# A change to a kernel

A Trainium2 kernel in raw Bass. Each change is traced through the code before it is run; then its result is given, and at the end why.

## The inputs

From the reference program:

~~~python
D_MODEL = 1024
BATCH = 1
SEQ = 512
DEPTH = 1
CHUNK = 64
Q_BLOCK = 128
N_HEADS = 8
QK_NOPE_DIM = 64
QK_ROPE_DIM = 32
V_HEAD_DIM = 64
Q_LORA_RANK = 512
KV_LORA_RANK = 256
MLA_WIDTH = N_HEADS * V_HEAD_DIM
ROPE_THETA = 10000.0
POOL_WINDOWS = (2, 4, 8, 16)
N_POOL_GROUPS = len(POOL_WINDOWS)
POOL_WIDTH = D_MODEL // 2
POOL_GROUP_DIM = POOL_WIDTH // N_POOL_GROUPS
MIX_WIDTH = MLA_WIDTH + POOL_WIDTH
IN_COLS = Q_LORA_RANK + KV_LORA_RANK + QK_ROPE_DIM + POOL_WIDTH
D_FF = 2816
LN_EPS = 1e-5
RMS_EPS = 1e-6
N_SUBLAYERS = 3
ALPHA = (2.0 * DEPTH) ** 0.25
BETA = (8.0 * DEPTH) ** -0.25
kernel_name = "hybrid_mla_multiscale_pool_macaron_deepnorm_adaln"
_drawn_inputs = setup_inputs
def setup_inputs(seed: int = 0) -> dict:
    key = jax.random.key(seed)
    ks = jax.random.split(key, 24)
    f32 = jnp.float32
    def nrm(k, shape, scale):
        return jax.random.normal(k, shape, f32) * scale
    x = jax.random.normal(ks[0], (BATCH, SEQ, D_MODEL), f32)
    c = jax.random.normal(ks[1], (BATCH, D_MODEL), f32)
    offsets = jax.random.randint(ks[2], (BATCH, 1), 0, 1024, dtype=jnp.int32)
    positions = offsets + jnp.arange(SEQ, dtype=jnp.int32)[None, :]
    return {
        'x': x,
        'c': c,
        'positions': positions,
        'ln_in_g': 1.0 + nrm(ks[3], (D_MODEL,), 0.02),
        'ln_in_b': nrm(ks[4], (D_MODEL,), 0.02),
        'w_ada': nrm(ks[5], (DEPTH, D_MODEL, N_SUBLAYERS * 3 * D_MODEL), 0.5 * D_MODEL ** -0.5),
        'b_ada': nrm(ks[6], (DEPTH, N_SUBLAYERS * 3 * D_MODEL), 0.02),
        'ffn1_w_in': nrm(ks[7], (DEPTH, D_MODEL, 2 * D_FF), D_MODEL ** -0.5),
        'ffn1_w_out': nrm(ks[8], (DEPTH, D_FF, D_MODEL), BETA * D_FF ** -0.5),
        'w_in': nrm(ks[9], (DEPTH, D_MODEL, IN_COLS), D_MODEL ** -0.5),
        'q_norm_g': 1.0 + nrm(ks[10], (DEPTH, Q_LORA_RANK), 0.02),
        'kv_norm_g': 1.0 + nrm(ks[11], (DEPTH, KV_LORA_RANK), 0.02),
        'w_uq': nrm(ks[12], (DEPTH, Q_LORA_RANK, N_HEADS * (QK_NOPE_DIM + QK_ROPE_DIM)), Q_LORA_RANK ** -0.5),
        'w_ukv': nrm(ks[13], (DEPTH, KV_LORA_RANK, N_HEADS * (QK_NOPE_DIM + V_HEAD_DIM)), KV_LORA_RANK ** -0.5),
        'pool_w': nrm(ks[14], (DEPTH, N_POOL_GROUPS, POOL_GROUP_DIM, POOL_GROUP_DIM), POOL_GROUP_DIM ** -0.5),
        'pool_b': nrm(ks[15], (DEPTH, N_POOL_GROUPS, POOL_GROUP_DIM), 0.02),
        'pool_scale': 1.0 + nrm(ks[16], (DEPTH, POOL_WIDTH), 0.02),
        'w_out': nrm(ks[17], (DEPTH, MIX_WIDTH, D_MODEL), BETA * MIX_WIDTH ** -0.5),
        'ffn2_w_in': nrm(ks[18], (DEPTH, D_MODEL, 2 * D_FF), D_MODEL ** -0.5),
        'ffn2_w_out': nrm(ks[19], (DEPTH, D_FF, D_MODEL), BETA * D_FF ** -0.5),
        'post_ln_g': 1.0 + nrm(ks[20], (DEPTH, N_SUBLAYERS, D_MODEL), 0.02),
        'post_ln_b': nrm(ks[21], (DEPTH, N_SUBLAYERS, D_MODEL), 0.02),
    }
def setup_inputs(seed=0):
    import zlib
    import numpy as np
    out = dict(_drawn_inputs(seed))
    spreads = {}
    factors = {'ln_in_g': 3.003,
     'ln_in_b': 2.864,
     'b_ada': 5.94,
     'q_norm_g': 8.0,
     'kv_norm_g': 8.0,
     'w_uq': 5.049,
     'pool_b': 8.0,
     'pool_scale': 8.0}
    for name, (base, spread) in spreads.items():
        noise = np.random.default_rng([zlib.crc32(name.encode()), seed]).standard_normal(out[name].shape)
        drawn = base * np.exp(spread * noise) if base else spread * noise
        out[name] = __import__('jax').numpy.asarray(drawn.astype(out[name].dtype))
    for name, factor in factors.items():
        out[name] = (out[name] * factor).astype(out[name].dtype)
    return out
~~~

## The kernel

This version passes the check below. Parts that the changes do not touch are left out, as marked.

~~~python
import math
from contextlib import ExitStack
import numpy as np
import concourse.bass as bass
from concourse import mybir
P = 128
TOK = 512
D = 1024
KD = D // P
D_FF = 2816
FT = D_FF // P
HEADS, NOPE, ROPE, VDIM = 8, 64, 32, 64
QR, KVR = 512, 256
KQ, KKV = QR // P, KVR // P
WINDOWS = (2, 4, 8, 16)
# ... lines 16 to 19 left out
ALPHA = 2.0 ** 0.25
LN_EPS, RMS_EPS = 1e-5, 1e-6
SUM_EPS = LN_EPS / ALPHA ** 2
# ... lines 23 to 26 left out
LEAD = 3
# ... lines 28 to 36 left out
DOWN = DPM * KD
# ... lines 38 to 43 left out
MX = F1_DOWN + DOWN
U_KNOPE = MX + N_PROJ
# ... lines 46 to 48 left out
F2 = MX + MIX
F2_DOWN = F2 + UP
UNITS = F2_DOWN + DOWN
S_UQ0 = U_UQ
FILL = ["q2", "q3", "q4", "q5", "p0", "p1", "q6", "q7", "p2", "p3"]
FILL_STEP = [3 * i // 2 for i in range(2 * len(FILL))]
# ... lines 55 to 61 stand in the diff
STEPS = HEADS * (TOK // P)
LAST_K = FT - 8 * (DPM - 1)
C_LNG = 0
C_LNB = C_LNG + 4 * KD
C_BADA = C_LNB + 4 * KD
# ... lines 67 to 71 left out
C_SIGN = C_FREQ + 1
C_RCNT = C_SIGN + 1
C_ID = C_RCNT + PADW
COLS = C_ID + P
# ... lines 76 to 78 left out
POOLED = [sum(d + 1 + 3 for d in range(g + 1)) for g in range(NPG)]
# ... lines 80 to 142 left out
def build(nc, xT, wunits, ada_w, c_rows, pos_rows, cols_dram, pool_w, outT):
    F32, F32R, BF16, I32 = (mybir.dt.float32, mybir.dt.float32r, mybir.dt.bfloat16, mybir.dt.int32)
    ALU, ACT, AX = mybir.AluOpType, mybir.ActivationFunctionType, mybir.AxisListType
    ADD, SUB, MUL = ALU.add, ALU.subtract, ALU.mult
    with ExitStack() as ctx:
        def sb(name, shape, dt=F32, where=ctx):
            return where.enter_context(nc.sbuf_tensor(name, shape, dt))
        def sem(name):
            return ctx.enter_context(nc.semaphore(name))
        cols = sb("cols", [P, COLS])
# ... lines 153 to 170 left out
        y0 = sb("y0", [P, TOK])
        tmp = sb("tmp", [P, TOK])
        rstd = sb("rstd", [P, TOK])
        shift = sb("shift", [P, TOK])
# ... lines 175 to 189 left out
        ident = cols[:, C_ID:C_ID + P]
# ... lines 191 to 239 left out
        pos_i = shift[:].bitcast(I32)
        ang, turns, k1, k2, r1, r2, r3 = (s_sum[:], q_sum[:], tmp[:], rstd[:], sq[:, 0, :],
                                          sq[:, 1, :], y0[:])
        bank = [ctx.enter_context(nc.psum_tensor(f"bank{b}", [P, TOK], F32)) for b in range(8)]
        Y0 = 4
        MEAN, SQR = (6, 6, 2, 6), (7, 7, 3, 7)
        S_BANK, T_BANK, PV_BANK, FILL_BANK = (0, 1), (2, 3), 4, (5, 6, 7)
        POOL_BANK = (7, 6, 4, 7)
        SHIFT_BANK = FILL_BANK[FILL.index("p0") % 3]
        OUT_BANK = [FILL_BANK[(len(FILL) + m) % 3] for m in range(3)] + [0, 1, 4]
# ... lines 250 to 255 stand in the diff
        def open_h(p, k):
            if p == 1:
                return h_hi[:, k, :], h_lo[:, k, :]
# ... lines 259 to 292 left out
        s_st = [None] + [sem(f"stats_done{p}") for p in range(1, 4)]
        s_rq = [None] + [sem(f"root_act{p}") for p in range(1, 4)]
        s_rv = [None] + [sem(f"root_dve{p}") for p in range(1, 4)]
        s_nx = [None] + [sem(f"normal_steps{p}") for p in range(1, 4)]
        s_hf = [sem(f"h_full{p}") for p in range(4)]
        s_hh = [sem(f"h_hi_done{p}") for p in range(4)]
# ... lines 299 to 323 left out
        s_win = sem("window_sums")
        s_ph, s_pl = sem("pool_hi"), sem("pool_lo")
        s_s, s_mask, s_max = sem("scores_done"), sem("scores_masked"), sem("row_max_done")
        s_exp = sem("exp_done")
# ... lines 328 to 333 stand in the diff
        T_KN = N_PROJ
        T_V = T_KN + HEADS // 2
        T_Q = T_V + QB
        T_END = T_Q + 2
# ... lines 338 to 340 left out
        def emptied(eng, t):
            if "a" in BY[t]:
                eng.wait_ge(s_eva, sum(EVA[:t + 1]))
            if "d" in BY[t]:
                eng.wait_ge(s_evd, sum(EVD[:t + 1]))
        def group_ready(eng, t):
            if t < T_V:
                at = (s_grp, t - T_KN + 1) if t < T_V - 1 else (s_used, U_KNOPE + 1)
            elif t < T_Q:
# ... lines 350 to 371 left out
        def _(sp):
            sp.dma_start(cols[:], cols_dram).then_inc(s_cols, 16)
# ... lines 374 to 377 left out
            sp.dma_start(c_act[:], c_rows).then_inc(s_c, 16)
            def unit(n):
                slot, width = n % RAWS, unit_width(n)
                if n >= RAWS:
                    sp.wait_ge(s_lo, n - RAWS + 1)
# ... lines 383 to 385 left out
                sp.dma_start(dst, source(n, wunits)).then_inc(s_raw[slot], 16)
            def ada(a):
                if a >= 2:
                    sp.wait_ge(s_adadone, ADA_FIRST + a - 1)
                sp.dma_start(ada_ring[:, a % 2, :], ada_w[ADA_FIRST + a]).then_inc(s_ada[a % 2], 16)
            for k in range(KD):
                if k < RAWS:
                    unit(k)
                for i, t in enumerate((KD + k, k)):
                    a = 2 * k + i
                    if a >= FIRST_RING:
                        sp.wait_ge(s_adadone, a - FIRST_RING + 1)
                    sp.dma_start(ada_first[:, a % FIRST_RING, :], ada_w[t])\
# ... lines 399 to 403 left out
            sp.dma_start(pos_i, pos_rows).then_inc(s_pos, 16)
# ... lines 405 to 411 left out
            for n in range(split_next(F1, EARLY + RING_TILES - 3) + RAWS + 1, MX + RAWS + LEAD):
                unit(n)
            sp.wait_ge(s_adadone, ADA)
            sp.wait_ge(s_used, MX)
            sp.dma_start(poolw[:], pool_w).then_inc(s_poolw, 16)
            for n in range(MX + RAWS + LEAD, MX + N_PROJ + RAWS + LEAD):
                unit(n)
            sp.wait_ge(s_krp, 3)
            sp.wait_ge(s_used, MX + N_PROJ)
            for r in (NOPE, NOPE + ROPE):
                sp.dma_start(K[r:r + ROPE, :, :],
# ... lines 423 to 433 stand in the diff
        def _(pe):
            mm = nc.tensor.matmul
            def mm3(out, lhs, rhs, first, last):
                (lh, ll), (rh, rl) = lhs, rhs
                mm(out, lh, rh, start=first, stop=False)
                mm(out, lh, rl, start=False, stop=False)
                return mm(out, ll, rh, start=False, stop=last)
# ... lines 441 to 444 left out
            def whole_unit(n, out, p=0):
                for k in range(KD):
                    if p and n in (MX + OPEN, F2 + OPEN):
# ... lines 448 to 450 left out
            def up(base, f, t):
                for j in range(2):
# ... lines 453 to 456 left out
                    elif j == 0 and t == 3:
                        pe.wait_ge(s_un[2], OPEN)
                    elif j == 0 and t == 4:
                        pe.wait_ge(s_prod[f], 1)
                    elif j == 1 and t == 2:
                        pe.wait_ge(s_wc, 2)
                    whole_unit(n, bank[up_bank(f, t) + j][:], 2 if f else 0)
            def transpose_x(k):
                if k >= 2:
                    pe.wait_ge(s_tfree, k - 1)
                for t in range(QB):
                    last = nc.tensor.transpose(bank[6 + k % 2][:, t * P:(t + 1) * P],
                                               x_tok[:, t, k * P:(k + 1) * P], ident)
                last.then_inc(s_tp, 1)
            def early_units():
# ... lines 472 to 483 left out
                for k in range(KD - 1):
# ... lines 485 to 496 left out
                    pe.wait_ge(s_hh[0], k + 1)
# ... lines 498 to 505 left out
            def shift_mean(p):
                pe.wait_ge(s_e[p], 1)
                mm(bank[MEAN[p]][:], ones_t[:], x[:, 0, :], start=True, stop=True).then_inc(s_cm[p], 1)
# ... lines 509 to 512 left out
            def stats_mean(p):
                pe.wait_ge(s_e[p], KD)
                mm(bank[MEAN[p]][:], ones_d[:], x[:, KD - 1, :], start=False, stop=True).then_inc(s_st[p], 1)
            def stats_square(p):
                pe.wait_ge(s_sq[p], KD)
                mm(bank[SQR[p]][:], ones_d[:], sq[:, (KD - 1) % 2, :], start=False, stop=True)\
                    .then_inc(s_st[p], 1)
# ... lines 520 to 537 left out
            def opening(p, base):
                if p == 2:
                    pe.wait_ge(s_e[2], SPLIT_TILES)
                for j in range(OPEN):
                    pe.wait_ge(s_lo, base + j + 1)
                    for k in range(KD):
                        if j == 0:
# ... lines 545 to 549 left out
                            elif k == 4:
                                stats_square(p)
                            elif k == KD - 1:
# ... lines 553 to 572 left out
                            stats_begin(p)
                        last = mm3(y, w(n, kk * P), rhs(k), k == 0,
                                   j == per - 1 and kk == k_last - 1)
                    last.then_inc(s_used, 1)
# ... lines 577 to 582 stand in the diff
                    for t in range(EARLY // 2, FT):
                        up(base, f, t)
                else:
                    opening(p, base)
                    for t in range(OPEN // 2, FT):
                        up(base, f, t)
                def ready(k):
                    if k % 8 == 0 and k < 16:
                        return s_al[f], k + 8
                    return (s_al[f], k + 1) if k >= 16 else None
# ... lines 593 to 598 stand in the diff
                if g == 0:
                    pe.wait_ge(s_poolw, 16)
                    pe.wait_ge(s_full, KKV + KQ)
                if g == NPG - 1:
                    pe.wait_ge(s_ps, 1)
                pe.wait_ge(s_win, POOLED[g])
                mm(bank[POOL_BANK[g]][:], poolw[:, g * P:(g + 1) * P], u[:, g, PADW:], start=True, stop=True)\
                    .then_inc(s_pg, 1)
            opening(1, MX)
            for t in range(OPEN, N_PROJ):
                pe.wait_ge(s_lo, MX + t + 1)
# ... lines 610 to 613 left out
                whole_unit(MX + t, bank[mix_bank(t)][:], 1)
                if t == 5:
                    pe.wait_ge(s_un[1], OPEN)
                    pe.wait_ge(s_msum, 1)
                    mm(bank[6][:], ones_t[:], s_sum[:], start=True, stop=True).then_inc(s_mst, 1)
                if t == 8:
                    pe.wait_ge(s_msum, KQ)
                    mm(bank[7][:], ones_t[:], q_sum[:], start=True, stop=True).then_inc(s_mst, 1)
# ... lines 622 to 733 left out
            for step in range(STEPS + QB):
# ... lines 735 to 738 left out
                if step == SHIFT_STEP:
                    pe.wait_ge(s_pr, 1)
                    mm(bank[SHIFT_BANK][:], ones_t[:], x[:, 0, :], start=True, stop=True).then_inc(s_cm[2], 1)
                if 0 <= step - 3 < STEPS:
                    transpose_probs(step - 3)
                if step in FILL_STEP:
                    fill(*divmod(FILL_STEP.index(step), 2))
# ... lines 746 to 755 left out
        def act_hi(act, n):
# ... lines 757 to 760 left out
            nc.scalar.activation(parts(n, 0, width)[0], raw[:, slot, 0:width], ACT.Copy)\
                .then_inc(s_hi, 1)
        def dve_lo(dve, n):
# ... lines 764 to 766 left out
            nc.vector.tensor_tensor(lo, raw[:, slot, 0:width], hi.bitcast(F32), SUB).then_inc(s_lo, 1)
        @block.scalar
        def _(act):
            fn = nc.scalar.activation
            def root(p, mean_at, split=None):
                act.wait_ge(s_st[p], mean_at)
                fn(tmp[:], bank[MEAN[p]][:], ACT.Square).then_inc(s_rq[p], 1)
                fn(shift[:], bank[MEAN[p]][:], ACT.Copy).then_inc(s_mc, 1)
                if split is not None:
                    act_hi(act, split)
                act.wait_ge(s_rv[p], 1)
# ... lines 778 to 783 stand in the diff
            def h_split(p, base):
                for m in range(KD):
                    act.wait_ge(s_nx[p], m + 1)
                    if m >= 2:
                        act.wait_ge(s_hl[p], m - 1)
                    fn(act_t[:, m % 2, :], x[:, m, :], ACT.Identity, scale=G[:, p, m:m + 1],
                       bias=B[:, p, m:m + 1]).then_inc(s_hf[p], 1)
                    act.wait_ge(s_hf[p], m + 1)
                    fn(norm_h(p, m)[0], act_t[:, m % 2, :], ACT.Copy).then_inc(s_hh[p], 1)
                    if m == 1:
                        act.wait_ge(s_r, p)
                        fn(s_sum[0:4, :], bank[SUM_BANK[p]][0:4, :], ACT.Copy).then_inc(s_rc, 1)
                    if m == 2:
                        act_hi(act, base + 1 + LEAD)
                    if m == 5:
                        act_hi(act, base + 2 + LEAD)
            def plain_high(p, m):
# ... lines 801 to 804 left out
                fn(open_h(p, m)[0], x[:, m, :], ACT.Identity, scale=G[:, p, m:m + 1]).then_inc(s_uh[p], 1)
            def square(p, m):
                if m == 0:
                    return
                if m == 1:
                    act.wait_ge(s_e[2] if p == 2 else s_xs[p], 1)
                    fn(q_sum[:], x[:, 0, :], ACT.Square).then_inc(s_sq[p], 1)
# ... lines 812 to 814 left out
                fn(sq[:, m % 2, :], x[:, m, :], ACT.Square).then_inc(s_sq[p], 1)
            def rope_tables():
# ... lines 817 to 819 left out
                fn(rope_t[64:96, :], rope_t[64:96, :], ACT.Sin, scale=-1.0,
                   bias=halfpi[64:96, :]).then_inc(s_ropet, 1)
                fn(rope_t[96:128, :], r1[96:128, :], ACT.Sin,
                   scale=cols[96:128, C_SIGN:C_SIGN + 1]).then_inc(s_ropet, 1)
            def up(base, f, a_hi):
                for t in range(FT + 1):
                    if t < FT and split_next(base, 2 * t) is not None and (f == 0 or t >= 2):
                        act_hi(act, split_next(base, 2 * t))
                    if t >= 1:
                        act.wait_ge(s_prod[f], t)
                        fn(a_hi[:, t - 1, :], act_t[:, (t - 1) % 2, :], ACT.Copy).then_inc(s_ah[f], 1)
# ... lines 831 to 834 left out
                    elif t < FT:
# ... lines 836 to 844 left out
            def ffn(base, f, p, a_hi):
                up(base, f, a_hi)
                for m in range(KD):
                    for j in range(DPM):
                        n = base + UP + DPM * m + j + LEAD
                        if j == DPM - 1 and m < KD - 1:
                            square(p, m)
                            if f == 0 and m == 1:
                                plain_high(p, 0)
                            if f == 0 and m >= 1:
# ... lines 855 to 865 stand in the diff
            def normal(t, i):
                fn(x_tok[:, t, i * TOK:(i + 1) * TOK], bank[TOKEN_BANK[i][t]][:], ACT.Identity,
                   scale=trstd[:, t:t + 1], bias=tshift[:, t:t + 1]).then_inc(s_xna, 1)
            def affine(k):
                act.wait_ge(s_tp, k + 1)
                fn(x[:, k, :], bank[6 + k % 2][:], ACT.Identity, scale=cols[:, C_LNG + k:C_LNG + k + 1],
                   bias=cols[:, C_LNB + k:C_LNB + k + 1]).then_inc(s_tfree, 1)
# ... lines 873 to 877 left out
            for k in range(KD):
# ... lines 879 to 882 left out
                fn(act_t[:, k % 2, :], x[:, k, :], ACT.Identity, scale=first_col[:, k, 0:1],
                   bias=first_col[:, k, 1:2]).then_inc(s_hf[0], 1)
                act.wait_ge(s_hf[0], k + 1)
                fn(h_hi[:, k, :], act_t[:, k % 2, :], ACT.Copy).then_inc(s_hh[0], 1)
# ... lines 887 to 894 left out
            h_split(1, MX)
            def opened(t, dst, sq_dst):
                act.wait_ge(s_un[1], t + 1)
                fn(sq_dst, dst, ACT.Square, bias=wb(MX + t))
                fn(dst, dst, ACT.Identity, bias=wb(MX + t)).then_inc(s_eva, 1)
            def latent(t, dst, sq_dst):
                act.wait_ge(s_used, MX + t + 1)
                fn(dst, bank[mix_bank(t)][:], ACT.Copy)
                fn(sq_dst, bank[mix_bank(t)][:], ACT.Square).then_inc(s_eva, 1)
                act_hi(act, MX + t + LEAD)
            def rms_root(which):
                act.wait_ge(s_mv, 4 * which + 1)
                fn(y0[:], var[:], ACT.Ln).then_inc(s_ma, 1)
                act.wait_ge(s_ma, 2 * which + 1)
                fn(y0[:], y0[:], ACT.Exp, scale=-0.5).then_inc(s_ma, 1)
# ... lines 910 to 917 left out
            for j in range(KKV):
                act.wait_ge(s_full, j + 1)
                fn(ckvn_hi[:, j, :], ckv[:, j, 0:TOK], ACT.Copy).then_inc(s_lh, 1)
# ... lines 921 to 925 left out
            for j in range(KQ):
                act.wait_ge(s_full, KKV + j + 1)
                fn(cqn_hi[:, j, :], cq[:, j, :], ACT.Copy).then_inc(s_lh, 1)
            act_hi(act, MX + 9 + LEAD)
            act_hi(act, MX + 10 + LEAD)
            for j in range(HEADS // 2):
                t = T_KN + j
                group_ready(act, t)
                fn(K[0:NOPE, 2 * j, :], bank[mix_bank(t)][0:NOPE, :], ACT.Copy).then_inc(s_eva, 1)
# ... lines 935 to 941 left out
            def pool_high(g):
                act.wait_ge(s_ps, g + 1)
                fn(h_hi[:, HEADS // 2 + g, :], act_t[:, g % 2, :], ACT.Copy).then_inc(s_ph, 1)
            pool_high(0)
            pool_high(1)
            for hd in range(2):
                t = T_Q + hd
                group_ready(act, t)
                fn(Q[0:NOPE, hd, :], bank[mix_bank(t)][0:NOPE, :], ACT.Copy).then_inc(s_eva, 1)
            act_hi(act, S_UQ0 + LEAD)
            for step in range(STEPS + 5):
# ... lines 953 to 959 left out
                if 0 <= step - 3 < STEPS:
# ... lines 961 to 964 left out
                    fn(PT[hd % 2][:, 0:i + 1, i * P:(i + 1) * P],
                       bank[T_BANK[(step - 3) % 2]][:, 0:(i + 1) * P].rearrange("p (j n) -> p j n", n=P), ACT.Copy)\
                        .then_inc(s_te, 1)
                if step % 6 == 0 and step < 36:
                    act_hi(act, S_FILL + step // 6 + LEAD)
                if step in (4, 6):
                    pool_high(step // 2)
                if AFFINE_STEP <= step < AFFINE_STEP + KD:
                    m = step - AFFINE_STEP
                    fn(x[:, m, :], x[:, m, :], ACT.Identity, scale=cols[:, C_LNG + KD + m:C_LNG + KD + m + 1],
                       bias=cols[:, C_LNB + KD + m:C_LNB + KD + m + 1]).then_inc(s_res[1], 1)
                if step - 1 in FILL_STEP[1::2]:
                    gi = FILL_STEP[1::2].index(step - 1)
                    if FILL[gi][0] == "q":
                        hd = int(FILL[gi][1])
                        fill_ready(act, gi)
                        fn(Q[0:NOPE, hd % QRING, :], bank[FILL_BANK[gi % 3]][0:NOPE, :], ACT.Copy).then_inc(s_qn, 1)
                if step >= 8 and step % QB == 0:
# ... lines 983 to 985 left out
                    fn(h_hi[r0:r0 + VDIM, hd // 2, :], bank[PV_BANK][r0:r0 + VDIM, :], ACT.Copy).then_inc(s_mh, 1)
            act_hi(act, S_A + 1 + LEAD)
            for m in range(KD):
                if m >= SPLIT_TILES:
                    act_hi(act, S_OUT + m - SPLIT_TILES + LEAD)
                if m == KD - 1:
                    preload(4, ACT.Ln)
                plain_high(2, m)
                square(2, m)
            root(2, 1, F2 + LEAD)
# ... lines 996 to 1005 stand in the diff
        def _(dve):
            tt, ts, stt, cp = (nc.vector.tensor_tensor, nc.vector.tensor_scalar,
                               nc.vector.scalar_tensor_tensor, nc.vector.tensor_copy)
            junk_ring = var[:].bitcast(BF16)
            junks = [var[:].bitcast(BF16), tmp[:].bitcast(BF16)]
            def ada(slot_ap, loaded, t, prev_done, junk=junk_ring):
# ... lines 1012 to 1014 left out
                stt(junk, slot_ap, 1.0, c_act[:], MUL, MUL, accum_out=mod[:, t:t + 1])\
# ... lines 1016 to 1023 left out
            def c8(c):
                return cols[:, c:c + KD]
            def add_bias(a, b):
                col(tt(modb[:, a:b], mod[:, a:b], cols[:, C_BADA + a:C_BADA + b], ADD))
            def derive_in(s):
                sh, sc = 3 * KD * s, 3 * KD * s + KD
                add_bias(sh, sh + 2 * KD)
                col(ts(scale1[:, s, :], modb[:, sc:sc + KD], 1.0, None, ADD))
                col(tt(G[:, s, :], scale1[:, s, :], c8(C_LNG + s * KD), MUL))
                col(tt(B0[:, s, :], scale1[:, s, :], c8(C_LNB + s * KD), MUL))
                col(tt(B[:, s, :], B0[:, s, :], modb[:, sh:sh + KD], ADD))
            def derive_gb(p):
                for i, c in enumerate((G, B)):
                    col(cp(gb[:, p - 1, :, i], c[:, p, :]))
                col(tt(gb[:, p - 1, :, 2], G[:, p, :], gb[:, p - 1, :, 0].bitcast(F32), SUB))
                tt(gb[:, p - 1, :, 3], B[:, p, :], gb[:, p - 1, :, 1].bitcast(F32), SUB).then_inc(s_gb, 1)
            def derive_gate(s):
                g = 3 * KD * s + 2 * KD
                add_bias(g, g + KD)
                col(ts(gate[:, s, :], modb[:, g:g + KD], (1.0 if s == 1 else 0.5) / ALPHA, None, MUL))
            def root(p, both_at, split=None):
                dve.wait_ge(s_st[p], both_at)
                dve.wait_ge(s_rq[p], 1)
                stt(var[:], bank[SQR[p]][:], SUM_EPS, tmp[:], ADD, SUB).then_inc(s_rv[p], 1)
                if split is not None:
                    dve_lo(dve, split)
                dve.wait_ge(s_mc, p)
                for m in range(3):
                    centre(p, m, shift)
                dve.wait_ge(s_rq[p], 3)
                tt(tmp[:], y0[:], y0[:], MUL).then_inc(s_rv[p], 1)
                dve.wait_ge(s_rv[p], 2)
# ... lines 1056 to 1061 stand in the diff
                dve.wait_ge(s_rv[p], 4)
                for m in range(KD):
                    if m >= 3:
                        centre(p, m, bank[MEAN[p]])
                    dve.wait_ge(s_cen[p], m + 1)
                    tt(x[:, m, :], x[:, m, :], bank[SQR[p]][:], MUL).then_inc(s_nx[p], 1)
                    if base is not None and m == 3:
                        dve_lo(dve, base + 1 + LEAD)
                    if base is not None and m == KD - 1:
                        dve_lo(dve, base + 2 + LEAD)
            def plain_low(p, m):
                dve.wait_ge(s_uh[p], m + 1)
                hi, lo = open_h(p, m)
                stt(lo, x[:, m, :], G[:, p, m:m + 1], hi.bitcast(F32), MUL, SUB).then_inc(s_ul[p], 1)
# ... lines 1076 to 1079 left out
            def residual(p, m, ready_at):
# ... lines 1081 to 1083 left out
                if m == 1:
                    dve.wait_ge(s_cm[p], 1)
                    cp(shift[:], bank[MEAN[p]][:]).then_inc(s_cc[p], 1)
                if m >= 1:
                    dve.wait_ge(s_xs[p], m + 1)
                stt(x[:, m, :], y_bank(p, m)[:], gate[:, p - 1, m:m + 1], x[:, m, :], MUL, ADD)\
                    .then_inc(s_e[p], 1)
            def product(base, f, t):
                dve.wait_ge(s_silu[f], t + 1)
                if f == 1 and t < OPEN // 2:
                    dve.wait_ge(s_un[2], 2 * t + 2)
                    stt(act_t[:, t, :], open_gu[t][1], wb(base + 2 * t + 1), act_t[:, t, :], ADD, MUL)\
# ... lines 1096 to 1145 left out
            def ffn(base, f, p):
# ... lines 1147 to 1150 left out
                for t in range(early, FT + 1):
                    for j in range(2):
                        if t < FT and (f == 0 or 2 * t + j >= LEAD):
# ... lines 1154 to 1166 left out
                for m in range(KD):
                    for j in range(DPM):
                        n = base + UP + DPM * m + j + LEAD
# ... lines 1170 to 1180 left out
                        derive_in(2)
                        derive_gb(2)
                        derive_gate(2)
                residual(p, KD - 1, (s_used, base + UP + DPM * KD))
# ... lines 1185 to 1192 stand in the diff
                    nc.vector.bn_stats(bn6[:, t, i, :], bank[TOKEN_BANK[i][t]][:]).then_inc(s_bn, 1)
            for t in range(QB):
                dve.wait_ge(s_bn, (BN_PARTS - 1) * QB + t + 1)
                nc.vector.bn_aggr(meanvar[:, t, :], bn6[:, t, :, :]).then_inc(s_bn, 1)
# ... lines 1197 to 1202 left out
            rt(ts(tvar[:], meanvar[:, :, 1], LN_EPS, None, ADD))
            rt(ts(ttmp[:].bitcast(I32), tvar[:].bitcast(I32), 1, None, ALU.logical_shift_right))
            rt(ts(trstd[:].bitcast(I32), ttmp[:].bitcast(I32), -1.0, float(ROOT_MAGIC), MUL, ADD))
            for i in range(ROOT_NEWTON):
                rt(tt(ttmp[:], trstd[:], trstd[:], MUL))
                rt(stt(ttmp[:], ttmp[:], -0.5, tvar[:], MUL, MUL))
                rt(stt(trstd[:], ttmp[:], 1.5, trstd[:], ADD, MUL))
            rt(stt(tshift[:], meanvar[:, :, 0], -1.0, trstd[:], MUL, MUL))
            assert nroot[0] == ROOT_STEPS
            dve.wait_ge(s_cact, 1)
            def first_low(k):
                dve.wait_ge(s_hh[0], k + 1)
                tt(h_lo[:, k, :], act_t[:, k % 2, :], h_hi[:, k, :].bitcast(F32), SUB).then_inc(s_hl[0], 1)
            dve.wait_ge(s_bp, 2)
            for k in range(KD):
                for i in range(2):
# ... lines 1219 to 1222 left out
                    stt(junks[a % 2], ada_first[:, a % FIRST_RING, :], 1.0, c_act[:], MUL, MUL,
                        accum_out=mod_pair[:, k, i:i + 1]).then_inc(s_adadone, 1)
                dve.wait_ge(s_adadone, 2 * k + 2)
                tt(first_col[:, k, :], mod_pair[:, k, :], bias_pair[:, k, :], ADD).then_inc(s_fc, 1)
# ... lines 1227 to 1238 left out
            def rms_newton(which, src, scale):
                dve.wait_ge(s_mst, which + 1)
                b = 4 * which
                ts(var[:], src, scale, RMS_EPS, MUL, ADD).then_inc(s_mv, 1)
                dve.wait_ge(s_ma, 2 * which + 2)
                tt(tmp[:], y0[:], y0[:], MUL).then_inc(s_mv, 1)
                dve.wait_ge(s_mv, b + 2)
                stt(tmp[:], tmp[:], -0.5, var[:], MUL, MUL).then_inc(s_mv, 1)
                dve.wait_ge(s_mv, b + 3)
                stt(src, tmp[:], 1.5, y0[:], ADD, MUL).then_inc(s_mv, 1)
                dve.wait_ge(s_mv, b + 4)
            def u_out(g):
                dve.wait_ge(s_used, MX + 3 + KQ + g + 1)
                cp(u[:, g, PADW:], bank[mix_bank(3 + KQ + g)][:]).then_inc(s_evd, 1)
            def opened(t, dst, rows=slice(0, P)):
                dve.wait_ge(s_used, MX + t + 1)
# ... lines 1255 to 1257 left out
                tt(dst, dst, bank[SQR[1]][rows, :], MUL).then_inc(s_un[1], 1)
# ... lines 1259 to 1265 left out
            stt(tmp[r, :], tmp[r, :], wb(MX + 2)[r, :], rope_t[r, :], ADD, MUL).then_inc(s_krp, 1)
            dve.wait_ge(s_krp, 1)
            cp(y0[64:96, :], tmp[96:128, :]).then_inc(s_krp, 1)
            dve.wait_ge(s_krp, 2)
            tt(k_rope[64:96, :], y0[64:96, :], tmp[64:96, :], ADD).then_inc(s_krp, 1)
# ... lines 1271 to 1283 left out
            for j in range(KQ):
                stt(cq[:, j, :], cq[:, j, :], qg[:, j:j + 1], bank[7][:], MUL, MUL).then_inc(s_full, 1)
# ... lines 1286 to 1296 left out
            def pool_scaled(g):
# ... lines 1298 to 1300 left out
                ts(act_t[:, g % 2, :], bank[POOL_BANK[g]][:], cols[:, C_PB + g:C_PB + g + 1],
                   cols[:, C_PS + g:C_PS + g + 1], ADD, MUL).then_inc(s_ps, 1)
# ... lines 1303 to 1311 left out
            for step in range(STEPS + 5):
# ... lines 1313 to 1325 left out
                if step - 1 in FILL_STEP[1::2]:
# ... lines 1327 to 1332 left out
                    else:
                        if n == 0:
                            dve.wait_ge(*res_done(1))
                        stt(x[:, n, :], src[:], gate[:, 1, n:n + 1], x[:, n, :], MUL, ADD).then_inc(s_pr, 1)
                if step % 6 == 2:
                    lo_after(S_FILL + step // 6)
                if step == SHIFT_STEP + 1:
                    dve.wait_ge(s_cm[2], 1)
                    cp(shift[:], bank[SHIFT_BANK][:]).then_inc(s_cc[2], 1)
                if step >= 8 and step % QB == 0:
# ... lines 1343 to 1345 left out
                    tt(h_lo[r0:r0 + VDIM, hd // 2, :], bank[PV_BANK][r0:r0 + VDIM, :],
                       h_hi[r0:r0 + VDIM, hd // 2, :].bitcast(F32), SUB).then_inc(s_ml, 1)
            def mixer_residual(m):
# ... lines 1349 to 1352 left out
                stt(x[:, m, :], y_bank(2, m)[:], gate[:, 1, m:m + 1], x[:, m, :], MUL, ADD).then_inc(s_e[2], 1)
# ... lines 1354 to 1368 left out
            for t in range(OPEN // 2):
                for j in range(2):
                    n, dst = 2 * t + j, open_gu[t][j]
                    dve.wait_ge(s_used, F2 + n + 1)
                    stt(dst, shift[:], wg(F2 + n), bank[OPEN_BANK[2][n]][:], MUL, ADD).then_inc(s_evu, 1)
                    dve.wait_ge(s_evu, n + 1)
                    tt(dst, dst, bank[SQR[2]][:], MUL).then_inc(s_un[2], 1)
            ffn(F2, 1, 3)
        @block.gpsimd
        def _(pool):
            tt, ts = nc.gpsimd.tensor_tensor, nc.gpsimd.tensor_scalar
            def h_low(p, m):
                pool.wait_ge(s_hh[p], m + 1)
                hi, lo = norm_h(p, m)
                tt(lo, act_t[:, m % 2, :], hi.bitcast(F32), SUB).then_inc(s_hl[p], 1)
# ... lines 1384 to 1395 left out
            def sums(p):
                if p != 2:
                    pool.wait_ge(s_cc[p], 1)
                    pool.wait_ge(*res_done(p - 1))
                    for m in range(KD):
                        tt(x[:, m, :], x[:, m, :], shift[:], SUB).then_inc(s_xs[p], 1)
                for m in range(1, KD - 1):
                    pool.wait_ge(s_e[p], m + 1)
                    if m == 1:
                        if p != 2:
                            pool.wait_ge(s_xs[p], 1)
                        tt(s_sum[:], x[:, 0, :], x[:, 1, :], ADD).then_inc(s_acc[p], 1)
                    else:
                        pool.wait_ge(s_acc[p], 2 * m - 2)
                        tt(s_sum[:], s_sum[:], x[:, m, :], ADD).then_inc(s_acc[p], 1)
                    pool.wait_ge(s_sq[p], m + 1)
                    tt(q_sum[:], q_sum[:], sq[:, m % 2, :], ADD).then_inc(s_acc[p], 1)
# ... lines 1413 to 1420 left out
            ts(bias_pair[:, :, 0], cols[:, C_BADA + KD:C_BADA + 2 * KD], 1.0, 0.0, ADD, ADD).then_inc(s_bp, 1)
            ts(bias_pair[:, :, 1], cols[:, C_BADA:C_BADA + KD], 1.0, 0.0, MUL, ADD).then_inc(s_bp, 1)
# ... lines 1423 to 1427 left out
            tt(s_sum[:], s_sum[:], sq[:, 0, :], ADD).then_inc(s_msum, 1)
            pool.wait_ge(s_eva, 4)
            tt(q_sum[:], q_sum[:], sq[:, 1, :], ADD).then_inc(s_msum, 1)
# ... lines 1431 to 1434 left out
            for j in (2, 3):
                pool.wait_ge(s_eva, 3 + j)
                pool.wait_ge(s_msum, j)
                tt(q_sum[:], q_sum[:], sq[:, j % 2, :], ADD).then_inc(s_msum, 1)
# ... lines 1439 to 1443 left out
            def windows(g):
# ... lines 1445 to 1447 left out
                for d in range(g + 1):
                    s, dst = 1 << d, wsum[:, d % 2, :]
                    win(tt(dst[:, 2 * s - 1:end], src[:, 2 * s - 1:end], src[:, s - 1:end - s], ADD))
                    src = dst
                wn, mean = WINDOWS[g], wsum[:, (g + 1) % 2, :]
                win(ts(mean[:, PADW:], src[:, PADW:], 1.0 / wn, 0.0, MUL, ADD))
                win(tt(mean[:, PADW:PADW + wn], src[:, PADW:PADW + wn],
                       cols[:, C_RCNT:C_RCNT + wn], MUL))
                win(tt(u[:, g, PADW:], mean[:, PADW:], u[:, g, PADW:], SUB))
                assert nwin[0] == POOLED[g]
            windows(0)
            for j in range(KQ):
                pool.wait_ge(s_lh, KKV + j + 1)
                tt(cqn_lo[:, j, :], cq[:, j, :], cqn_hi[:, j, :].bitcast(F32), SUB).then_inc(s_ll, 1)
            for g in range(1, NPG):
                windows(g)
            def pool_low(g):
                pool.wait_ge(s_ph, g + 1)
                tt(h_lo[:, HEADS // 2 + g, :], act_t[:, g % 2, :],
                   h_hi[:, HEADS // 2 + g, :].bitcast(F32), SUB).then_inc(s_pl, 1)
            low_after = {0: 0, 1: 1, 4: 2, 6: 3}
            for step in range(STEPS):
                n = (step % QB + 1) * P
                pool.wait_ge(s_inv, step + 1)
                ts(prob[:, step % 4, 0:n], prob[:, step % 4, 0:n], inverse[:, step:step + 1], 0.0, MUL, ADD)\
# ... lines 1473 to 1475 left out
                if step in SHIFTED_AFTER:
                    m = SHIFTED_AFTER[step]
                    pool.wait_ge(s_cc[2], 1)
                    pool.wait_ge(s_pr, min(m + 1, SPLIT_TILES) if m < SPLIT_TILES else 1)
                    tt(x[:, m, :], x[:, m, :], shift[:], SUB).then_inc(s_xs[2], 1)
# ... lines 1481 to 1489 stand in the diff
    import concourse.bacc as bacc
    from concourse.bass_utils import run_bass_kernel_spmd
    a = {k: np.asarray(v) for k, v in inputs.items()}
    def tiles(w):
# ... lines 1494 to 1508 left out
    units[MX:MX + N_PROJ] = tiles(proj)
# ... lines 1510 to 1525 left out
    cols = np.concatenate([
# ... lines 1527 to 1546 left out
~~~

## The check

Each version is built for the chip and then run in the instruction-level simulator with its race detector on. The run must end, and the outputs must be finite and agree with the reference within bounds. A version can fail by a data race, a semaphore race, a deadlock, NaN or inf, wrong values, a read of memory that it has not written, or a refusal by the build. The simulator fills memory that was never written with NaN and refuses most reads of bytes that still belong to an earlier tile.

## Change 1, to the kernel above

~~~diff
--- before.py
+++ after.py
@@ -55,7 +55,13 @@
 SHIFT_STEP = FILL_STEP[2 * FILL.index("p0") + 1] + 3
 SHIFTED_AFTER = {18: 0, 19: 1, 20: 4, 21: 5, 22: 6, 23: 7, 27: 2, 30: 3}
 AFFINE_STEP = 4
-POOL_LAST = (1, 4, 6)
+LAST_DVE = (0, 1)
+LAST_POOL = (2, 3, 4)
+LAST_PE = (5, 6, 7)
+LAST_SCALED = (0, 1, 2, 3, 5, 6, 7)
+LAST_ACT_OUT = (0, 1, 2, 5)
+LAST_POOL_OUT = (3, 6)
+LAST_STORED = (0, 1, 4, 2, 3, 5, 6, 7)
 S_FILL = S_UQ0 + 1
 S_A = S_FILL + len(FILL) // 2
 S_OUT = S_A + SPLIT_TILES // 2
@@ -250,6 +256,7 @@
         OUT_BANK += OUT_BANK[0:2]
         def y_bank(p, m):
             return bank[OUT_BANK[m] if p == 2 else Y0 + m % 2]
+        ROOT_BANK, CENTRED_BANK = (0, 1, 2), (3, 4, 5)
         OPEN_BANK = {1: (0, 1, 2, 3), 2: (0, 1, 4, 5)}
         SUM_BANK = {1: 5, 2: 7}
         open_gu = [(sq[:, 0, :], sq[:, 1, :]), (y0[:], tmp[:])]
@@ -328,6 +335,7 @@
         s_t, s_te = sem("probs_transposed"), sem("pt_ready")
         s_pv, s_inv, s_nrm = sem("pv_done"), sem("row_sum_inverse"), sem("probs_normalised")
         s_pf, s_mc = sem("pool_finished"), sem("mean_copied")
+        s_pc = sem("centred_by_matmul")
         s_cen = [None] + [sem(f"centred{p}") for p in range(1, 4)]
         s_mh, s_ml = sem("attn_hi"), sem("attn_lo")
         block = ctx.enter_context(nc.Block())
@@ -423,11 +431,15 @@
                              k_rope[NOPE:NOPE + ROPE, None, :].to_broadcast([ROPE, HEADS, TOK])).then_inc(s_kall, 16)
             for n in range(MX + N_PROJ + RAWS + LEAD, UNITS):
                 unit(n)
-            for m in range(KD):
-                if m in POOL_LAST:
-                    sp.wait_ge(s_pf, POOL_LAST.index(m) + 1)
+            for m in LAST_STORED:
+                if m in LAST_ACT_OUT:
+                    sp.wait_ge(s_hh[3], LAST_ACT_OUT.index(m) + 1)
+                elif m == 4:
+                    sp.wait_ge(s_pf, len(LAST_POOL) + 2)
+                elif m in LAST_POOL_OUT:
+                    sp.wait_ge(s_pf, len(LAST_POOL) + 3 + LAST_POOL_OUT.index(m))
                 else:
-                    sp.wait_ge(s_hh[3], m + 1 - sum(n < m for n in POOL_LAST))
+                    sp.wait_ge(s_nx[3], len(LAST_SCALED) + 1)
                 sp.dma_start(outT[m], x[:, m, :]).then_inc(s_out, 16)
             sp.wait_ge(s_out, 16 * KD)
         @block.tensor
@@ -577,6 +589,12 @@
             def down(base, per, p, rhs, k_last, ready):
                 for m in range(KD):
                     down_tile(base, per, p, rhs, k_last, m, ready)
+            def last_centred():
+                for b, m in zip(CENTRED_BANK, LAST_PE):
+                    mm(bank[b][:], ident, x[:, m, :], start=True, stop=False)
+                pe.wait_ge(s_mc, 3)
+                for b in CENTRED_BANK:
+                    mm(bank[b][:], ident, shift[:], start=False, stop=True).then_inc(s_pc, 1)
             def ffn(base, f, p, a_hi, a_lo):
                 if f == 0:
                     early_units()
@@ -593,6 +611,7 @@
                 down(base + UP, DPM, p + 1, lambda k: (a_hi[:, k, :], a_lo[:, k, :]), LAST_K, ready)
                 if f == 1:
                     stats_end(p + 1)
+                    last_centred()
             pe.wait_ge(s_ones, 2)
             ffn(F1, 0, 0, a_hi1, a_lo1)
             def pool_group(g):
@@ -778,6 +797,14 @@
                 fn(y0[:], var[:], ACT.Ln).then_inc(s_rq[p], 1)
                 act.wait_ge(s_rq[p], 2)
                 fn(y0[:], y0[:], ACT.Exp, scale=-0.5).then_inc(s_rq[p], 1)
+            def last_root():
+                act.wait_ge(s_st[3], 1)
+                fn(tmp[:], bank[MEAN[3]][:], ACT.Square).then_inc(s_rq[3], 1)
+                fn(shift[:], bank[MEAN[3]][:], ACT.Copy, scale=-1.0).then_inc(s_mc, 1)
+                act.wait_ge(s_rv[3], 1)
+                fn(y0[:], bank[SQR[3]][:], ACT.Abs_reciprocal_sqrt).then_inc(s_rq[3], 1)
+                act.wait_ge(s_rv[3], 4)
+                fn(rstd[:], bank[ROOT_BANK[2]][:], ACT.Copy).then_inc(s_rq[3], 1)
             def preload(n, func):
                 act.wait_ge(s_ones, 3)
                 fn(unused[:, n:n + 1], halfpi[:], func)
@@ -855,11 +882,14 @@
                                 plain_high(p, m)
                         if n < UNITS:
                             act_hi(act, n)
-                preload(2 + f, ACT.Ln)
+                preload(2 + f, ACT.Abs_reciprocal_sqrt if f else ACT.Ln)
                 if f == 0:
                     plain_high(p, KD - 1)
                 square(p, KD - 1)
-                root(p, 1, MX + LEAD if f == 0 else None)
+                if f == 0:
+                    root(p, 1, MX + LEAD)
+                else:
+                    last_root()
             act.wait_ge(s_c, 16)
             fn(c_act[:], c_act[:], ACT.Silu).then_inc(s_cact, 1)
             act_hi(act, 0)
@@ -996,10 +1026,8 @@
             preload(5, ACT.Silu)
             h_split(2, F2)
             ffn(F2, 1, 3, a_hi2)
-            for m in range(KD):
-                if m in POOL_LAST:
-                    continue
-                act.wait_ge(s_nx[3], m + 1)
+            for m in LAST_ACT_OUT:
+                act.wait_ge(s_nx[3], LAST_SCALED.index(m) + 1)
                 fn(x[:, m, :], x[:, m, :], ACT.Identity, scale=cols[:, C_LNG + 3 * KD + m:C_LNG + 3 * KD + m + 1],
                    bias=cols[:, C_LNB + 3 * KD + m:C_LNB + 3 * KD + m + 1]).then_inc(s_hh[3], 1)
         @block.vector
@@ -1056,6 +1084,39 @@
                 stt(tmp[:], tmp[:], -0.5, var[:], MUL, MUL).then_inc(s_rv[p], 1)
                 dve.wait_ge(s_rv[p], 3)
                 stt(bank[SQR[p]][:], tmp[:], 1.5, y0[:], ADD, MUL).then_inc(s_rv[p], 1)
+            def last_norm():
+                mean, square = bank[MEAN[3]], bank[SQR[3]]
+                z, w, r = (bank[b] for b in ROOT_BANK)
+                dve.wait_ge(s_st[3], 1)
+                centre(3, 0, mean)
+                dve.wait_ge(s_st[3], 2)
+                dve.wait_ge(s_rq[3], 1)
+                stt(square[:], square[:], SUM_EPS, tmp[:], ADD, SUB).then_inc(s_rv[3], 1)
+                centre(3, 1, mean)
+                dve.wait_ge(s_rv[3], 1)
+                dve.wait_ge(s_rq[3], 2)
+                tt(z[:], square[:], y0[:], MUL).then_inc(s_rv[3], 1)
+                dve.wait_ge(s_rv[3], 2)
+                stt(w[:], z[:], -0.5, y0[:], MUL, MUL).then_inc(s_rv[3], 1)
+                dve.wait_ge(s_rv[3], 3)
+                stt(r[:], w[:], 1.5, y0[:], ADD, MUL).then_inc(s_rv[3], 1)
+                dve.wait_ge(s_rv[3], 4)
+                for m in LAST_SCALED:
+                    if m in LAST_DVE:
+                        dve.wait_ge(s_cen[3], m + 1)
+                        scaled = tt(x[:, m, :], x[:, m, :], r[:], MUL)
+                    elif m in LAST_POOL:
+                        dve.wait_ge(s_pf, LAST_POOL.index(m) + 1)
+                        scaled = tt(x[:, m, :], x[:, m, :], r[:], MUL)
+                    else:
+                        dve.wait_ge(s_pc, LAST_PE.index(m) + 1)
+                        dve.wait_ge(s_rq[3], 3)
+                        scaled = tt(x[:, m, :], bank[CENTRED_BANK[LAST_PE.index(m)]][:], rstd[:], MUL)
+                    scaled.then_inc(s_nx[3], 1)
+                m, c = LAST_SCALED[-1], 3 * KD + LAST_SCALED[-1]
+                dve.wait_ge(s_nx[3], len(LAST_SCALED))
+                ts(x[:, m, :], x[:, m, :], cols[:, C_LNG + c:C_LNG + c + 1],
+                   cols[:, C_LNB + c:C_LNB + c + 1], MUL, ADD).then_inc(s_nx[3], 1)
             def centre(p, m, mean):
                 tt(x[:, m, :], x[:, m, :], mean[:], SUB).then_inc(s_cen[p], 1)
             def normalise(p, base=None):
@@ -1185,8 +1246,11 @@
                 if f == 0:
                     plain_low(p, KD - 2)
                     plain_low(p, KD - 1)
-                root(p, 2, MX + LEAD if f == 0 else None)
-                normalise(p, MX if f == 0 else None)
+                if f == 0:
+                    root(p, 2, MX + LEAD)
+                    normalise(p, MX)
+                else:
+                    last_norm()
             for i in range(BN_PARTS):
                 for t in range(QB):
                     dve.wait_ge(s_tok, QB * i + t + 1)
@@ -1481,9 +1545,18 @@
             sums(2)
             h_split(2)
             ffn(1, 3, a_hi2, a_lo2)
-            for m in POOL_LAST:
+            pool.wait_ge(s_mc, 3)
+            for m in LAST_POOL:
+                tt(x[:, m, :], x[:, m, :], shift[:], ADD).then_inc(s_pf, 1)
+            pool.wait_ge(s_pf, len(LAST_POOL))
+            pool.wait_ge(s_rq[3], 3)
+            tt(x[:, 4, :], x[:, 4, :], rstd[:], MUL).then_inc(s_pf, 1)
+            for m in (4, *LAST_POOL_OUT):
                 c = 3 * KD + m
-                pool.wait_ge(s_nx[3], m + 1)
+                if m == 4:
+                    pool.wait_ge(s_pf, len(LAST_POOL) + 1)
+                else:
+                    pool.wait_ge(s_nx[3], LAST_SCALED.index(m) + 1)
                 ts(x[:, m, :], x[:, m, :], cols[:, C_LNG + c:C_LNG + c + 1],
                    cols[:, C_LNB + c:C_LNB + c + 1], MUL, ADD).then_inc(s_pf, 1)
 def kernel(**inputs):
~~~

### Trace

1. The hunks in order.
 - Constants: `POOL_LAST` gives way to `LAST_DVE`, `LAST_POOL`, `LAST_PE`, `LAST_SCALED`, `LAST_ACT_OUT`, `LAST_POOL_OUT`, `LAST_STORED`.
 - `ROOT_BANK` 0, 1, 2 and `CENTRED_BANK` 3, 4, 5; new semaphore `s_pc`.
 - SP: the eight stores get a new order and waits on `s_hh[3]`, `s_pf`, `s_nx[3]`.
 - PE: `last_centred` writes banks 3-5 from `ident`, x[5..7] and `shift`.
 - ACT: `last_root` writes `tmp`, `shift` (negated), `y0`, `rstd`; the preload function changes; the final affine covers tiles 0, 1, 2, 5.
 - DVE: `last_norm` uses banks 6, 7, 0, 1, 2, 3, 4, 5 and x.
 - Pool: centres tiles 2, 3, 4, scales tile 4, applies the affine to 4, 3, 6.

2. Tile coverage. Centring: 0, 1 on DVE, 2-4 on Pool, 5-7 on PE. Scaling: DVE runs `LAST_SCALED`, every tile but 4, and Pool takes 4. Affine: ACT 0, 1, 2, 5; Pool 4, 3, 6; DVE `LAST_SCALED[-1]` = 7. Each tile gets each stage once. The affine column is 3*KD+m = 24+m on both gain and offset, the same index ACT uses.

3. Counts of `s_pf`. Pool centring takes it to 3, `rstd` scaling of tile 4 to 4, affine 4 to 5, affine 3 to 6, affine 6 to 7. SP waits 3+2 = 5 for tile 4, 3+3+0 = 6 for tile 3, 7 for tile 6. DVE waits 1 for tile 2 and 2 for tile 3. All agree.

4. Counts of `s_nx[3]`. Tiles 0, 1, 2, 3, 5, 6, 7 give 1 to 7, the last affine gives 8. ACT waits 1, 2, 3 and, for tile 5, index 4 + 1 = 5. Pool waits 4 for tile 3 and 6 for tile 6. SP waits 7+1 = 8 for tile 7. DVE waits 7 itself before its affine, covering its own read after write. `s_hh[3]` reaches 4 and SP waits 1, 2, 3, 4 for 0, 1, 2, 5.

5. Does any wait form a cycle? Chain: `s_st[3]` 1 lets ACT do Square (`s_rq` 1) and Copy (`s_mc` 3, after 1 and 2 from the earlier roots). `s_st[3]` 2 and `s_rq` 1 let DVE write bank 7 (`s_rv` 1), ACT then raises `s_rq` 2, DVE raises `s_rv` 2, 3, 4, ACT raises `s_rq` 3. PE needs only `s_mc` 3; Pool needs `s_mc` 3 then `s_rq` 3. DVE tile 2 needs `s_pf` 1, which Pool gives before it waits on `s_rq`. No cycle. Each semaphore is raised by one engine.

6. Could x be overwritten while a statistic still reads it? DVE centring of x[0] waits only `s_st[3]` 1. `stats_mean` needs `s_e[3]` 8. Pool's chain over m = 1..6 waits `s_sq` m+1 and its own `s_acc` before the following sum, so the squares of x[0] and x[1] are finished before the later sums that feed the mean. For tiles 2-4 Pool waits `s_mc` 3, which ACT raises after all its squares; ACT is FIFO by the Trainium skill's PSUM page. The square matmul reads `sq`, not x. The middle statistics lines are left out, but the chain stands on printed waits for tiles 2-4.

7. PE overlap with x[5..7]. `last_centred` follows `stats_end`, whose mean step waits `s_e[3]` 8, so x is complete. DVE overwrites x[5] only after `s_pc` 1, x[6] after 2, x[7] after 3; each increment sits on the bank's second matmul, and matmuls complete in order. Nothing else writes those tiles before.

8. Old bank contents. Banks 4 and 5 held y tiles 6 and 7; their last reads are residuals counted in `s_e[3]` 8. Banks 0-3 served the up projection; products passed DVE, ACT and the splits before the down matmuls could use them. `start=True` opens one group per bank, so clearing `has_written` hurts no open group. The second matmul adds -mean, since `shift` was copied with scale -1. Pool likewise ADDs `shift`, while DVE SUBtracts the bank. Signs agree.

9. Buffer reuse. `shift` formerly held the first tile's column mean for Pool's `s_xs[3]` subtractions; each residual m>=1 waits `s_xs` m+1, so `s_e[3]` 8 precedes ACT's rewrite. `rstd` is written by ACT after `s_rv[3]` 4 and read by DVE and Pool after `s_rq[3]` 3. `y0` and `tmp` are written ahead of the awaited counts.

10. Operand rules. Each DVE op has at most one PSUM input: x with mean, square with `tmp`, square with `y0`, z with `y0`, w with `y0`, x with r, centred bank with `rstd`. All writes to PSUM are fp32. Pool touches only SBUF. The matmuls use `ident` from the F32 `cols` and x, which sibling matmuls already take; `shift` is F32. x's declaration is left out.

11. Values. The estimate y is of v^-1/2; z = v·y, w = -0.5·z·y, r = (w+1.5)·y is one Newton step, which squares a small seed error. Is `Abs_reciprocal_sqrt` on v sound? v includes `SUM_EPS`, so it is positive. The skill lists accuracy trouble for `Rsqrt` and `Reciprocal` and does not say for this function. The Newton step covers a coarse seed. The dummy preload reads `halfpi`, positive, after `s_ones` 3.

12. PSUM bank sharing. After `s_st[3]` 1, ACT `Square` reads bank 6 while DVE `centre(3, 0, mean)` reads it too; ACT's Copy can meet `centre(3, 1, mean)`. After `s_rv[3]` 4, ACT copies bank 2 while DVE multiplies x[0] by it. The old root had DVE use `shift` after `s_mc` there. The Trainium skill's PSUM page says read against read on one bank and quadrant raises `PSUM_COLLISION` on hardware. All of these are reads on both sides. The check is the simulator's race detector, and reads alone leave no ordering of values at stake; whether it counts a pair of reads as a bank conflict is not shown by printed lines. This remains the main risk.

13. Other pairs on these banks. ACT reads bank 7 after `s_rv[3]` 1, following DVE's write; DVE next touches it after `s_rq[3]` 2, and reads only. DVE writes 0, 1, 2 while PE writes 3, 4, 5, disjoint. Bank 2's write is ordered before ACT's read by `s_rv[3]` 4.

14. Weighing. Counts, coverage, signs and write orderings close. The riskiest new access with a write is Pool's in-place centring of x[2..4], closed by `pool.wait_ge(s_mc, 3)`. The unsettled points are the read-read sharing of banks 6 and 2, then the new activation function. The forecast is a pass, with a data race report as the likeliest alternative.

Verdict before the run: it passes the check (chance of passing: 72 in 100).

### Result

The version failed with a data race.

~~~text
PsumBankConflict: PSUM bank conflict (core 0): Activation READ(bank6) and the earlier DVE READ(bank6) both use PSUM bank 6, partitions 0-31, and nothing orders them: the earlier instruction is DVE instruction #627 and engine Activation is only synchronized with DVE instructions through #626.
Prior Instruction I-7728 : DVE TensorTensor wait:S[stats_done3]>=1 out=[dt.float32@x_set:[[4096, 128], [1, 512]]] in=[dt.float32@x_set:[[4096, 128], [1, 512]], dt.float32@bank6_set:[[512, 128], [1, 512]]] op=AluOpType.subtract  update:S[centred3]++1
Current Instruction I-6331 : ACT Activation wait:S[stats_done3]>=1 out=[dt.float32@tmp_set:[[512, 128], [1, 512]]] in=[dt.float32@bank6_set:[[512, 128], [1, 512]], 0, 1, 0] func=ActivationFunctionType.Square  update:S[root_act3]++1
~~~

## Trying a fix

Step 12 names this pair. DVE's `centre(3, 0, mean)` and ACT's `Square` both read bank 6 after `stats_done3` 1, unordered. ACT's `Copy` against `centre(3, 1, mean)`, and bank 2's `Copy` against DVE's scaling, need the same ordering: DVE must await `s_mc` 3 and `s_rq[3]` 3.

~~~diff
--- before.py
+++ after.py
@@ -1088,9 +1088,9 @@
                 mean, square = bank[MEAN[3]], bank[SQR[3]]
                 z, w, r = (bank[b] for b in ROOT_BANK)
-                dve.wait_ge(s_st[3], 1)
-                centre(3, 0, mean)
                 dve.wait_ge(s_st[3], 2)
                 dve.wait_ge(s_rq[3], 1)
                 stt(square[:], square[:], SUM_EPS, tmp[:], ADD, SUB).then_inc(s_rv[3], 1)
+                dve.wait_ge(s_mc, 3)
+                centre(3, 0, mean)
                 centre(3, 1, mean)
                 dve.wait_ge(s_rv[3], 1)
@@ -1102,4 +1102,5 @@
                 stt(r[:], w[:], 1.5, y0[:], ADD, MUL).then_inc(s_rv[3], 1)
                 dve.wait_ge(s_rv[3], 4)
+                dve.wait_ge(s_rq[3], 3)
                 for m in LAST_SCALED:
                     if m in LAST_DVE:
~~~

Both DVE reads of bank 6 now follow ACT's `Square` and `Copy`, and every DVE read of bank 2 follows ACT's copy into `rstd`. ACT raises `s_mc` to 3 before it waits for `s_rv[3]` 1, and `s_rq[3]` 3 needs only `s_rv[3]` 4, so no cycle arises. Counts are unchanged. The remaining risks are the new activation function and bank reuse behind left-out lines; a pass is likelier. Chance of passing: 82 in 100.

The patched version passed the check.

The pass confirms the three edits together. No run tested the bank 2 wait alone, and the patched version was not run on a chip. The patch cures the fault with real dependencies. It gives up centring x[0] before `s_st[3]` 2 and the overlap of ACT's two bank 6 reads and its bank 2 copy with DVE's reads. The later `dve.wait_ge(s_rq[3], 3)` in the `else` branch is now redundant.

## Why change 1 failed

The Trainium skill's PSUM page gives the rule: two engines must not access one bank and quadrant at once, "reads against reads included". Before the change, DVE's `root` waited for `s_rq[p]` 1 and `s_mc`, and centred from `shift` in SBUF first. A chip would be exposed too: the page measured such overlapping reads raising `PSUM_COLLISION` on 20 of 20 executes, mostly with wrong data. This kernel on a chip: not run.

The trace in hindsight. Step 12 went wrong. It found the pair and cited the page's rule, then set it aside: "reads alone leave no ordering of values at stake". It left open whether the detector counts a pair of reads; the run shows that it does. The passing kernel showed the care needed: to centre x, DVE reads `bank[MEAN[p]]` only in `normalise`, for tiles 3 and up, after `root` has waited for `s_mc` and so after ACT is done with the bank.

The step's two further overlaps were also real by the code, though no run reports them. In the patched version both centrings follow `s_mc` 3, and the scaling loop, with its reads of `r`, follows `s_rq[3]` 3. Step 14 listed the read-read sharing as unsettled and a data race as the likeliest alternative, but still forecast a pass, although no printed wait ordered the pairs.

To carry over. When a change adds or moves a PSUM access, or drops a wait around one, list the accesses of other engines to the same bank and quadrant and require an order between them, even if both only read. On trn2 two such accesses can collide whatever the values; different banks, or different quadrants of one bank, do not collide.
